# A change to a kernel

A Trainium2 kernel in raw Bass. Each change is traced through the code before it is run; then its result is given, and at the end why.

## The inputs

From the reference program:

~~~python
D_MODEL = 1024
BATCH = 1
SEQ = 512
DEPTH = 2
N_MIXERS = 2
D_FF = 4 * D_MODEL
NORM_EPS = 1e-6
GLA_HEADS = 4
GLA_DK = D_MODEL // 2 // GLA_HEADS
GLA_DV = D_MODEL // GLA_HEADS
GLA_GATE_RANK = 16
GLA_TAU = 16.0
GLA_CHUNK = 64
GLA_IN = 2 * GLA_HEADS * GLA_DK + 2 * D_MODEL + GLA_GATE_RANK
DIFF_HEADS = 8
DIFF_DH = D_MODEL // DIFF_HEADS // 2
DIFF_DV = 2 * DIFF_DH
DIFF_IN = 3 * D_MODEL
ROPE_THETA = 500000.0
ROPE_DIM = DIFF_DH // 4
Q_BLOCK = 128
N_GLA = (DEPTH + 1) // 2
N_DIFF = DEPTH // 2
DEPTH_2 = 1
CHUNK = 64
A_HEADS = 4
A_HEAD_DIM = 128
A_WIDTH = A_HEADS * A_HEAD_DIM
A_KV_RANK = 128
IDX_HEADS = 8
IDX_DIM = 64
TOPK_MAX = 256
B_HEADS = 4
B_KEY_DIM = 128
B_VAL_DIM = 128
B_WIDTH = B_HEADS * B_VAL_DIM
B_FORGET = B_HEADS * B_KEY_DIM
D_MIX = A_WIDTH + B_WIDTH
REL_BUCKETS = 32
REL_MAX_DIST = 256
DEEPNORM_ALPHA = (2.0 * DEPTH_2) ** 0.25
DEEPNORM_BETA = (8.0 * DEPTH_2) ** -0.25
LN_EPS = 1e-5
RMS_EPS = 1e-6
_drawn_inputs = setup_inputs
def setup_inputs(seed=0):
    out = dict(first_inputs(seed))
    for name, value in second_inputs(seed + 1).items():
        if name != "x":
            out[name + "_2"] = value
    return out
def setup_inputs(seed=0):
    import zlib
    import numpy as np
    out = dict(_drawn_inputs(seed))
    spreads = {}
    factors = {'gla_b_a': 4.622,
     'gla_b_r': 8.0,
     'gla_norm_g': 5.562,
     'diff_subln_g': 5.791,
     'w_uk_2': 3.377,
     'kv_norm_g_2': 8.0,
     'rel_bias_2': 8.0,
     'lb_logits_2': 5.344,
     'hgrn_norm_g_2': 5.994,
     'ln_b_2': 2.869}
    for name, (base, spread) in spreads.items():
        noise = np.random.default_rng([zlib.crc32(name.encode()), seed]).standard_normal(out[name].shape)
        drawn = base * np.exp(spread * noise) if base else spread * noise
        out[name] = __import__('jax').numpy.asarray(drawn.astype(out[name].dtype))
    for name, factor in factors.items():
        out[name] = (out[name] * factor).astype(out[name].dtype)
    return out
~~~

## The kernel

This version passes the check below. Parts that the changes do not touch are left out, as marked.

~~~python
import math
from contextlib import ExitStack
import numpy as np
import concourse.bass as bass
from concourse import mybir
F = mybir.dt.float32
R = mybir.dt.float32r
I32 = mybir.dt.int32
U32 = mybir.dt.uint32
ALU = mybir.AluOpType
ACT = mybir.ActivationFunctionType
AX = mybir.AxisListType
# ... lines 13 to 43 left out
class Signals:
# ... lines 45 to 57 left out
    def done(self, name, *key):
# ... lines 59 to 61 left out
        return self.count_up(of, name, key, 1, self.engine, self.order)
    def landed(self, name, *key):
        return self.count_up("dma_" + name, name, key, 16, "", 0)
    def count_up(self, of, name, key, by, engine, order):
        self.count[of] = n = self.count.get(of, 0) + by
        was = self.table.setdefault((name, key), (of, n, engine, order))
        assert was == (of, n, engine, order), (name, key)
        return self.sem(of), by
    def at(self, name, *key):
        return (name, key) + self.table.get((name, key), ("", 0, "", 0))
# ... lines 72 to 74 left out
class Engine:
    def __init__(self, op, sig, real):
        self.op, self.sig, self.real, self.value, self.order = op, sig, real, {}, {}
    def wait_ge(self, *events):
        if not self.real:
            return
        for name, key, of, value, engine, order in events:
            assert value > 0, (name, key)
# ... lines 83 to 88 left out
class Ring:
# ... lines 90 to 93 left out
    def take(self, key, *ends):
        i = self.n % len(self.bufs)
        self.n += 1
        self.place[key] = i
        before, self.ends[i] = self.ends.get(i, self.first), ends
        return self.bufs[i], [self.sig.at(*e) for e in before]
    def buf(self, key):
        return self.bufs[self.place.get(key, 0)]
def block_size(b):
    return 16 if b == 0 else 72 if b == TWO + 4 else 128
FIRST = 7
BANKS = {0: 0, 1: 2, 2: 3, 3: 4, 4: 5, 5: 6, 6: 1}
THIRD = {MLP0 + 2: 7, DIFF + 2: 7, DIFF_WO + 3: 8, MLP1 + 2: 9, TWO + 2: 9}
def raw_of(b):
    return b if b < FIRST else b % 3
def slot_of(b):
    if b >= TWO_WO + 3:
        return b - TWO_WO + 7
    return THIRD.get(b, b if b < FIRST else (b - sum(b > n for n in THIRD)) % 3)
# ... lines 113 to 116 left out
for _b in range(FIRST, TWO_WO + 3):
# ... lines 118 to 122 left out
def raw_before(b):
    return {FIRST: 1, FIRST + 1: 2, FIRST + 2: 0}.get(b, b - 3)
# ... lines 125 to 133 left out
def due(tasks, n):
    return [(kind, a, n - first) for first, kind, a, steps in tasks if 1 <= n - first <= steps]
GLA_TASKS = []
for _h in range(4):
    _n = 1 + 6 * _h
    _first = [6, 6, 8, 8, 7, 6, 6] if _h == 0 else [_n, _n + 1, _n + 2, _n + 3, _n + 3, _n + 4, _n + 5]
    GLA_TASKS += [(_first[0], "v", (_h, 0), 1), (_first[1], "v", (_h, 1), 1), (_first[2], "ks", _h, 1)]
    GLA_TASKS += [(_first[3], "head", _h, 4)] + ([(_first[4], "gates", _h + 1, 1)] if 0 < _h < 3 else [])
    GLA_TASKS += [(_first[5], "r", (_h, 0), 1), (_first[6], "r", (_h, 1), 1)]
# ... lines 143 to 153 left out
for _b in list(range(FIRST, GLA_WO + 6)) + list(range(MLP0, MLP0 + 64)):
# ... lines 155 to 157 left out
def top_rounds():
    left, out = {}, {}
    for n in range(6, 28):
# ... lines 161 to 163 left out
        for _ in range(2 if 10 <= n <= 12 else 3):
            i = max(left, key=lambda i: left[i] and 16 + left[i] - (6 if i == 3 and left[i] < 13 else 0))
# ... lines 166 to 170 left out
def build(nc, D, out):
    ctx = ExitStack()
    with ctx:
# ... lines 174 to 319 left out
        def sync_program(e):
            def weights(b):
# ... lines 322 to 324 left out
                if b >= FIRST:
# ... lines 326 to 356 left out
            for b in range(FIRST, FIRST + 3):
                weights(b)
            for b in range(FIRST, MLP0):
# ... lines 360 to 413 left out
        def pe_program(e):
            mm = e.op.matmul
            def open_block(b):
                e.wait_ge(at("w_hi", b))
# ... lines 418 to 420 left out
                elif b >= FIRST:
# ... lines 422 to 488 left out
            def sum_over_rows(key, src, ready):
                to, free = TB.take(key, ("rows_ln", key))
                e.wait_ge(ready, *free)
                mm(to, ones[:], src, start=True, stop=True).then_inc(*done("rows", key))
# ... lines 493 to 561 left out
            def gla_tick(n):
                for kind, a, step in due(GLA_TASKS, n):
                    if kind == "v":
                        to, free = TB.take(("gv",) + a, ("g_v",) + a)
                        e.wait_ge(at("evac_a", GLA + 6 * a[0] + a[1]), at("con"), *free)
                        turned(to, TA.buf(("gv",) + a)).then_inc(*done("g_vt", *a))
                    elif kind == "ks":
                        to, free = TB.take(("gk", a), ("g_ks", a))
                        e.wait_ge(at("g_kst", a), *free)
                        turned(to, TD.buf(("kst", a))).then_inc(*done("g_kt", a))
                    elif kind == "head" and step == 1:
                        gla_scores(a)
                        gla_states(a, 0)
                    elif kind == "head" and step == 2:
                        gla_states(a, 4)
                    elif kind == "head" and step == 3:
                        gla_out(a)
                    elif kind == "head":
                        sum_over_rows(("g", a), TA.buf(("gs", a, 0)), at("g_ss", a))
            gla_gates(0)
            for b in range(FIRST, GLA_WO):
# ... lines 583 to 585 left out
                gla_tick(b)
                if b == FIRST + 1:
# ... lines 588 to 600 left out
            wo(GLA_WO, 6, lambda k: at("o_lo", GLA_WO, k), lambda n: gla_tick(GLA_WO + n))
# ... lines 602 to 639 left out
            def diff_turn(h, *blocks):
                key = ("dp", h, blocks[0])
                to, free = TB.take(key, ("d_pT", h, blocks[0]))
# ... lines 643 to 662 left out
            def diff_tick(n):
                for kind, a, step in due(DIFF_TASKS, n):
# ... lines 665 to 867 left out
            def two_tick(n):
                for kind, a, step in due(TWO_TASKS, n):
# ... lines 870 to 924 left out
        def act_program(e):
            act = e.op.activation
            def w_hi(b):
                if b >= BLOCKS:
                    return
                m = block_size(b)
                e.wait_ge(at(f"raw{raw_of(b)}", b))
                if b > TWO_WO + 3:
                    e.wait_ge(at("proj", TWO_WO - 1))
                elif b == TWO_WO + 3:
                    e.wait_ge(at("r_o", 3))
                elif b == DIFF_WO + 3:
                    e.wait_ge(at("d_sc", 7, 1))
                elif b >= FIRST and b not in THIRD:
                    e.wait_ge(at("proj", SLOT_BEFORE[b]))
                act(WH[slot_of(b)][:, :, 0:m], RAWS[raw_of(b)][:, 0:8 * m].rearrange("p (k m) -> p k m", k=8),
                    ACT.Copy).then_inc(*done("w_hi", b))
            def w_next(b):
                for n in NEXT_WEIGHTS.get(b, ()):
                    w_hi(n)
# ... lines 945 to 956 left out
            def rstd(src, ready, to, key, eps=0):
                e.wait_ge(ready, at("eps"))
                act(to, src, ACT.Ln, scale=1.0 / 1024, bias=epsb[:, eps:eps + 1]).then_inc(*done("rln", *key))
                e.wait_ge(at("rln", *key))
                act(to, to, ACT.Exp, scale=-0.5).then_inc(*done("rstd", *key))
            def rstd_half(i, s):
                rstd(TB.buf(("stat", i, s))[:, HALF[s]], at("stat", i, s), RS[:, HALF[s]], (i, s))
            def rows_rstd(key, to, n, *signal):
                e.wait_ge(at("rows", key))
                act(to, TB.buf(key), ACT.Ln, scale=1.0 / n, bias=epsb[:, 0:1]).then_inc(*done("rows_ln", key))
                e.wait_ge(at("rows_ln", key))
# ... lines 968 to 1009 left out
            def copied(b, key, *ends, scale=1.0):
                to, free = TA.take(key, *ends)
                e.wait_ge(at("proj", b), *free)
                act(to, bank(b), ACT.Copy, scale=scale).then_inc(*done("evac_a", b))
            def silu_exp(b, key, ends, bias=0.0):
                to, free = TA.take(key, ends)
                e.wait_ge(at("proj", b), *free)
                act(to, bank(b), ACT.Exp, scale=-1.0, bias=bias).then_inc(*done("s_exp", b))
            def silu_inverse(b, key):
                s = TA.buf(key)
# ... lines 1020 to 1027 left out
                to, free = TA.take(("sq", 0, j), ("stat", 0, j))
                e.wait_ge(at(f"x{j // 2}", j // 2), *free)
                act(to, X[:, j, :], ACT.Square).then_inc(*done("sq", 0, j))
            e.wait_ge(at("c_row"))
            act(cs, CPS, ACT.Exp, scale=-1.0).then_inc(*done("c_exp"))
            square_first(0)
            square_first(1)
            e.wait_ge(at("c_one"))
            act(cs, cs, ACT.Ln).then_inc(*done("c_ln"))
            e.wait_ge(at("c_ln"))
            act(cs, cs, ACT.Exp, scale=-1.0).then_inc(*done("c_inv"))
            for j in range(2, 8):
                square_first(j)
            w_hi(1)
            w_hi(0)
            rstd(PS[:, 7, :], at("stat", 0, 7), RS[:], (0,))
            for j in range(8):
                h_tile(j)
                if j < 5:
                    w_hi(j + 2)
            def gates_first(h):
                a1, free = TA.take(("ga1", h), ("g_en", h), ("g_td", h))
                e.wait_ge(at("z", h), *free)
                act(a1, Z(h), ACT.Abs, bias=V("b_a", h)).then_inc(*done("g_abs", h))
                e.wait_ge(at("g_abs", h))
                act(a1, a1, ACT.Exp, scale=-1.0).then_inc(*done("g_e", h))
                e.wait_ge(at("g_e", h))
                act(a1, a1, ACT.Ln, bias=1.0).then_inc(*done("g_ln", h))
            def gates_then(h):
                a1, a2 = TA.buf(("ga1", h)), TD.buf(("ga2", h))
                EB, EN, EK = (EX[:, h % 2, i, :] for i in range(3))
                e.wait_ge(at("g_scan", h))
                if h > 1:
                    e.wait_ge(at("evac_d", GLA + 6 * (h - 2) + 3), at("g_dec", h - 2))
                act(EB, a1, ACT.Exp, scale=1.0 / 16).then_inc(*done("g_eb", h))
                act(EN, a1, ACT.Exp, scale=-1.0 / 16).then_inc(*done("g_en", h))
                e.wait_ge(at("g_td", h))
                act(EK, a2, ACT.Exp, scale=-1.0 / 16).then_inc(*done("g_ek", h))
            def core_free(h):
                if h > 1:
                    e.wait_ge(at("g_o", h - 2), at("g_y", h - 2, 1))
            def gla_tick(n):
                for kind, a, step in due(GLA_TASKS, n):
                    if kind == "v":
                        h, v = a
                        e.wait_ge(at("g_vt", *a))
                        core_free(h)
                        act(gvT[:, h % 2, :, v * 128:(v + 1) * 128], four(TB.buf(("gv",) + a)),
                            ACT.Copy).then_inc(*done("g_v", *a))
                    elif kind == "ks":
                        e.wait_ge(at("g_kt", a))
                        core_free(a)
                        act(ksT[:, a % 2, :], TB.buf(("gk", a)), ACT.Copy).then_inc(*done("g_ks", a))
                    elif kind == "gates":
                        gates_then(a)
                    elif kind == "r":
                        silu_inverse(GLA + 6 * a[0] + 4 + a[1], ("r",) + a)
                    elif kind == "head" and step == 3:
                        for v in range(2):
                            to, free = TA.take(("gs", a, v), *([("g_y", a, 1)] if v == 0 else [("o_lo", GLA_WO, 2 * a)]))
                            e.wait_ge(at("g_o", a), *free)
                            act(to, PS[:, 6 + v, :], ACT.Square).then_inc(*done("g_sq", a, v))
                    elif kind == "head" and step == 4:
                        rows_rstd(("g", a), TA.buf(("gs", a, 0)), 256, "g_rs", a)
                        for v in range(2):
                            o_hi(GLA_WO, 2 * a + v, TA.buf(("gs", a, 1)) if v == 0 else TD.buf(("gs2", a)), at("g_y", a, v))
            def gla_evac(b):
                h, j = divmod(b - GLA, 6)
                if j < 2:
                    copied(b, ("gv", h, j), ("g_vt", h, j))
                elif j > 3:
                    v = j - 4
                    silu_exp(b, ("r", h, v), ("g_r", h, v), nbr[:, 2 * h + v:2 * h + v + 1])
                    core_free(h)
                    act(rg[:, h % 2, v, :], bank(b), ACT.Identity, bias=V("b_r", 2 * h + v)).then_inc(*done("evac_a", b))
            e.wait_ge(at("proj", 0))
            act(al[:], bank(0)[0:16, :], ACT.Copy).then_inc(*done("evac_a", 0))
            gla_evac(1)
            w_hi(FIRST)
            gla_evac(2)
# ... lines 1108 to 1116 stand in the diff
                    gates_first(b // 6 + 1)
                gla_tick(b)
                if b == FIRST + 1:
                    gates_first(1)
                elif b == FIRST + 2:
                    gates_then(1)
                w_next(b)
            for n in range(6):
                gla_tick(GLA_WO + n)
            for j in range(7):
                w_next(GLA_WO + j)
                square(1, j)
            def hidden(first, g, c):
                b = first + 16 * g + c
                to, free = TA.take(("relu", b), ("o_hi", first + 16 * g, c), ("m_sq", b))
                e.wait_ge(at("proj", b), *free)
                act(to, bank(b), ACT.Relu).then_inc(*done("evac_a", b))
                e.wait_ge(at("evac_a", b))
                if g:
                    e.wait_ge(at("proj", first + 16 * g - 1))
                act(Oh[:, c, :], to, ACT.Square).then_inc(*done("o_hi", first + 16 * g, c))
            def angles(step):
                if step == 4:
                    ang, nn = WK[:, 0, :], WK[:, 1, :]
                    e.wait_ge(at("ang"))
                    act(RSn[:], ang, ACT.Sin).then_inc(*done("sin"))
                    e.wait_ge(at("ang2"))
                    act(RC[:], nn, ACT.Sin).then_inc(*done("cos"))
                    e.op.preload_act_table_set("natural_log_exp_and_others")
                elif step == 5:
                    e.wait_ge(at("lam_sum"))
                    act(lam2[:, 2:4], lam2[:, 0:2], ACT.Exp).then_inc(*done("lam_exp"))
            def rel_copies(step):
                h = step - 5
                if 0 <= h <= 4:
                    to, free = TA.take(("rel", h), (f"scr{h}", h))
                    e.wait_ge(at("rel_pe", h), *free)
                    act(to, TB.buf(("rel", h)), ACT.Copy).then_inc(*done("rel_copy", h))
                if step == 7:
                    e.wait_ge(at("lb_d"))
                    act(lb2[:, 1:3, :], lb2[:, 1:3, :], ACT.Exp).then_inc(*done("lb_exp"))
            def mlp(first, i, extra):
                border(i)
                for g in range(4):
                    for c in range(8):
                        b = first + 16 * g + c
                        hidden(first, g, c)
                        if g == 0:
                            extra(c)
                        w_next(b)
                    for d in range(8):
                        b = first + 16 * g + 8 + d
                        if g == 0:
                            extra(8 + d)
                        if b not in SPLIT:
                            w_next(b)
                        if g == 3 and d < 7:
                            square(i + 1, d)
            mlp(MLP0, 1, angles)
            border(2)
            def diff_exp(h, *blocks):
                for i in blocks:
                    L, sl = 128 * (i + 1), dst[:, (h * 4 + i) % 8, :]
                    e.wait_ge(at("d_max", h, blocks[-1]))
                    for m in range(2):
                        to, free = WA.take((f"p{m}", h, i), ("d_p", h, i) if m == 0 else ("d_pt", h, i or 2))
                        e.wait_ge(*free)
                        act(to[:, 0:L], SCORES(i)[:, m, :], ACT.Exp, bias=sl[:, m:m + 1],
                            accum_out=sl[:, 2 + m:3 + m]).then_inc(*done("d_exp", h, i, m))
            def diff_copy(h, i):
                to, free = WA.take(("pT", h, i), ("d_o", h, i))
                L = 256 if i == 1 else T
                e.wait_ge(at("d_pt", h, i), *free)
                act(to[:, 0:L], TB.buf(("dp", h, i))[:, 0:L], ACT.Copy).then_inc(*done("d_pT", h, i))
            def diff_values(h):
                e.wait_ge(at("d_vt", h))
                if h > 2:
                    e.wait_ge(at("d_o", h - 3, 1))
                act(dvT[:, h % 3], four(TB.buf(("dv", h))), ACT.Copy).then_inc(*done("d_v", h))
            def diff_square(h):
# ... lines 1197 to 1206 left out
            def diff_tick(n):
                for kind, a, step in due(DIFF_TASKS, n):
# ... lines 1209 to 1249 left out
            w_hi(DIFF_WO + 3)
# ... lines 1251 to 1340 left out
            def two_tick(n):
                for kind, a, step in due(TWO_TASKS, n):
# ... lines 1343 to 1370 left out
            for n, (kind, h) in enumerate(ORDER_2):
# ... lines 1372 to 1406 left out
                if n == 28:
                    w_hi(TWO_WO + 3)
            for n in range(30, 38):
                two_tick(n)
            for b in range(TWO_WO + 4, BLOCKS):
                w_hi(b)
# ... lines 1413 to 1417 left out
        def dve_program(e):
            tt, ts, stt = e.op.tensor_tensor, e.op.tensor_scalar, e.op.scalar_tensor_tensor
            def w_lo(b):
# ... lines 1421 to 1423 left out
                e.wait_ge(at("w_hi", b))
# ... lines 1425 to 1486 left out
                e.wait_ge(at("proj", b), at("mod", layer, t + j))
                stt(X[:, j, :], bank(b), gates_of[first][:, j:j + 1], X[:, j, :], ALU.mult,
                    ALU.add).then_inc(*done("evac_d", b))
            def residual_half(first, b, s):
                layer, t = gate_mod[first]
                x = X[:, 7, HALF[s]]
                e.wait_ge(at("proj", b) if s else at("half", b), at("mod", layer, t + 7))
                stt(x, half(b, s), gates_of[first][:, 7:8], x, ALU.mult, ALU.add).then_inc(*done("evac_d", b, s))
            def o_lo(stage, k, src, before=None):
                e.wait_ge(at("o_hi", stage, k))
                tt(Ol[:, k, :], src, Oh[:, k, :].bitcast(F), ALU.subtract).then_inc(*done("o_lo", stage, k))
            def one_more(b, key):
                s = TA.buf(key)
                e.wait_ge(at("s_exp", b))
                ts(s, s, 1e18, 1.0, ALU.min, ALU.add).then_inc(*done("s_one", b))
            cs = TMD[:].rearrange("p a t -> p (a t)")
            e.op.memset(ones[:], 1.0).then_inc(*done("one"))
            e.wait_ge(at("c_exp"))
            ts(cs, cs, 1e18, 1.0, ALU.min, ALU.add).then_inc(*done("c_one"))
            e.wait_ge(at("c_inv"))
            tt(CB[:], CPS, cs, ALU.mult).then_inc(*done("cact"))
            e.wait_ge(at("vec"))
            ts(nbr[:], V("b_r", 0, 8), -1.0, None, ALU.mult).then_inc(*done("nbr"))
            e.op.memset(epsb[:, 0:1], EPS)
            e.op.memset(epsb[:, 1:2], LN_EPS / ALPHA ** 2).then_inc(*done("eps"))
            ada(0)
            ada(1)
            w_lo(1)
            w_lo(0)
            ada(2)
            ada(3)
            x_norm_first(0)
            x_norm_first(1)
            for j in range(8):
                if j < 6:
                    ada(2 * j + 4)
                h_low_first(j)
                if j < 6:
                    x_norm_first(j + 2)
                if j < 5:
                    w_lo(j + 2)
                if j < 6:
                    ada(2 * j + 5)
            def gates_first(h):
                a2, free = TD.take(("ga2", h), ("g_ek", h))
                e.wait_ge(at("g_abs", h), *free)
                ts(a2, Z(h), V("b_a", h), 0.0, ALU.add, ALU.min).then_inc(*done("g_min", h))
            def gates_then(h):
                a1, a2 = TA.buf(("ga1", h)), TD.buf(("ga2", h))
                e.wait_ge(at("g_min", h), at("g_ln", h))
                tt(a2, a2, a1, ALU.subtract).then_inc(*done("g_log", h))
                e.wait_ge(at("g_log", h), at("con"))
                e.op.tensor_tensor_scan(a1, C("scan"), a2, 0.0, ALU.mult, ALU.add).then_inc(*done("g_scan", h))
                e.wait_ge(at("g_scan", h))
                tt(chunks(a2), chunks(a1), chunks(a1)[:, :, 63:64].to_broadcast([P, 8, 64]),
                   ALU.subtract).then_inc(*done("g_td", h))
                e.wait_ge(at("g_eb", h))
                e.op.tensor_copy(gdec[:, h, :], chunks(EX[:, h % 2, 0, :])[:, :, 63]).then_inc(*done("g_dec", h))
            def gla_states(h, n0):
                for n in range(n0, min(n0 + 4, 7)):
                    src = G45.buf(("gst", h, n0, n % 2))[:, (n - n0) // 2 * 256:((n - n0) // 2 + 1) * 256]
                    e.wait_ge(at("g_kv", h, n0, n % 2))
                    if n == 0:
                        if h:
                            e.wait_ge(at("g_o", h - 1))
                        e.op.tensor_copy(GS[:, 0, :], src).then_inc(*done("g_state", h, 0))
                    else:
                        e.wait_ge(at("g_state", h, n - 1), at("g_dec", h))
                        stt(GS[:, n, :], GS[:, n - 1, :], gdec[:, h, n:n + 1], src, ALU.mult,
                            ALU.add).then_inc(*done("g_state", h, n))
            def gla_norm(h):
                b, s1 = h % 2, TA.buf(("gs", h, 0))
                s3, free = TD.take(("gs2", h), ("o_lo", GLA_WO, 2 * h + 1))
                on = [TA.buf(("gs", h, 1)), s3]
                e.wait_ge(at("g_rs", h), at("g_ss", h), *free)
                for v in range(2):
                    stt(on[v], PS[:, 6 + v, :], V("gla_g", v), s1, ALU.mult, ALU.mult).then_inc(*done("g_x", h, v))
                for v in range(2):
                    e.wait_ge(at("g_x", h, v), at("g_r", h, v))
                    tt(on[v], on[v], rg[:, b, v, :], ALU.mult).then_inc(*done("g_y", h, v))
# ... lines 1567 to 1573 stand in the diff
                            e.wait_ge(at("g_o", a - 2))
                        tt(four(sct[:, a % 2, :]), four(TB.buf(("gsc", a))), tri, ALU.mult).then_inc(*done("g_sct", a))
                        gla_states(a, 0)
                    elif kind == "head" and step == 2:
                        gla_states(a, 4)
                    elif kind == "head" and step == 4:
                        gla_norm(a)
                    elif kind == "gates":
                        gates_then(a)
                    elif kind == "r":
                        h, v = a
                        b = GLA + 6 * h + 4 + v
                        e.wait_ge(at("s_inv", b), at("evac_a", b))
                        tt(rg[:, h % 2, v, :], rg[:, h % 2, v, :], TA.buf(("r",) + a), ALU.mult).then_inc(*done("g_r", *a))
            def core_free(h):
                if h > 1:
                    e.wait_ge(at("g_o", h - 2), at("g_y", h - 2, 1))
            def gla_evac(b):
                h, j = divmod(b - GLA, 6)
                if j == 2:
                    kst, free = TD.take(("kst", h), ("g_kt", h))
                    e.wait_ge(at("proj", b), at("g_ek", h), *free)
                    tt(kst, bank(b), EX[:, h % 2, 2, :], ALU.mult).then_inc(*done("g_kst", h))
                    core_free(h)
                    tt(ki[:, h % 2, :], bank(b), EX[:, h % 2, 1, :], ALU.mult).then_inc(*done("evac_d", b))
                elif j == 3:
                    e.wait_ge(at("proj", b), at("g_eb", h))
                    core_free(h)
                    stt(qd[:, h % 2, :], bank(b), 128.0 ** -0.5, EX[:, h % 2, 0, :], ALU.mult,
                        ALU.mult).then_inc(*done("evac_d", b))
                elif j > 3:
                    one_more(b, ("r", h, j - 4))
            w_lo(FIRST)
            gates_first(0)
            w_lo(FIRST + 1)
            gates_then(0)
            w_lo(FIRST + 2)
            for b in (3, 4, 6, 5):
# ... lines 1612 to 1622 stand in the diff
            for n in range(6):
                gla_tick(GLA_WO + n)
            for j in range(7):
                residual(GLA_WO, GLA_WO + j, j)
                slot(GLA_WO + j)
            def hidden(first, g, c):
                b, r = first + 16 * g + c, TA.buf(("relu", first + 16 * g + c))
                q, free = TD.take(("q", b), ("o_lo", first + 16 * g, c))
                e.wait_ge(at("evac_a", b), *free)
                tt(q, r, r, ALU.mult).then_inc(*done("m_sq", b))
                e.wait_ge(at("m_sq", b))
                if g:
                    e.wait_ge(at("proj", first + 16 * g - 1))
                o_lo(first + 16 * g, c, q)
            def angles(step):
                ang, nn = WK[:, 0, :], WK[:, 1, :]
                if step == 1:
                    e.wait_ge(at("pos"))
                    e.op.tensor_copy(ang, posi[:]).then_inc(*done("ang_mid", 0))
                    e.wait_ge(at("ang_mid", 0))
                    ts(ang, ang, C("freq"), None, ALU.mult).then_inc(*done("ang_mid", 1))
                    e.wait_ge(at("ang_mid", 1))
                    ts(nn, ang, 1.0 / TWO_PI, 12582912.0, ALU.mult, ALU.add).then_inc(*done("ang_mid", 2))
                    e.wait_ge(at("ang_mid", 2))
                    ts(nn, nn, -12582912.0, None, ALU.add).then_inc(*done("ang_mid", 3))
                elif step == 2:
                    for n, c in enumerate((C1, C2, C3)):
                        e.wait_ge(at("ang_mid", 3 + n))
                        stt(ang, nn, -c, ang, ALU.mult, ALU.add).then_inc(*done("ang_mid", 4 + n))
                elif step == 3:
                    e.wait_ge(at("ang_mid", 6))
                    ts(ang, ang, 3.1415925, -3.1415925, ALU.min, ALU.max).then_inc(*done("ang"))
                    e.wait_ge(at("ang"))
                    stt(nn, ang, -1.0, ang, ALU.mult, ALU.max).then_inc(*done("ang_mid", 7))
                    e.wait_ge(at("ang_mid", 7))
                    ts(nn, nn, -1.0, math.pi / 2, ALU.mult, ALU.add).then_inc(*done("ang2"))
                elif step == 4:
                    l4 = lamb[:].rearrange("p (a b d) -> p a b d", a=2, b=2)
                    e.wait_ge(at("lam"))
                    tt(l4[:, :, 0, :], l4[:, :, 0, :], l4[:, :, 1, :], ALU.mult).then_inc(*done("ang_mid", 8))
                    e.wait_ge(at("ang_mid", 8))
                    e.op.reduce_sum(lam2[:, 0:2], l4[:, :, 0, :], axis=AX.X).then_inc(*done("lam_sum"))
                elif step == 5:
                    e.wait_ge(at("lam_exp"))
                    tt(lam2[:, 4:5], lam2[:, 3:4], lam2[:, 2:3], ALU.subtract).then_inc(*done("ang_mid", 9))
                    e.wait_ge(at("ang_mid", 9))
                    ts(nlam, lam2[:, 4:5], -LAMBDA_INIT, None, ALU.add).then_inc(*done("nlam"))
                    ts(subg, V("sub_g"), 1.0 - LAMBDA_INIT, None, ALU.mult).then_inc(*done("subg"))
            def lower_bounds(step):
                if step == 6:
                    l0, l1 = V("lb", 0, 4), V("lb", 4, 4)
                    e.wait_ge(at("proj", MLP1 - 1))
                    tt(lb2[:, 0, :], l0, l1, ALU.max).then_inc(*done("lb_mid", 0))
                    e.wait_ge(at("lb_mid", 0))
                    tt(lb2[:, 1, :], l0, lb2[:, 0, :], ALU.subtract)
                    tt(lb2[:, 2, :], l1, lb2[:, 0, :], ALU.subtract).then_inc(*done("lb_d"))
                    ts(MK[0], C("adm"), -1.0, -NEG, ALU.mult, ALU.min).then_inc(*done("mask", 0))
                elif step == 7:
                    e.wait_ge(at("lb_exp"))
                    tt(lb2[:, 3, :], lb2[:, 1, :], lb2[:, 2, :], ALU.add).then_inc(*done("lb_mid", 1))
                    e.wait_ge(at("lb_mid", 1))
                    e.op.reciprocal(lb2[:, 3, :], lb2[:, 3, :]).then_inc(*done("lb_mid", 2))
                    e.wait_ge(at("lb_mid", 2))
                    tt(lb2[:, 4, :], lb2[:, 1, :], lb2[:, 3, :], ALU.mult).then_inc(*done("lb_mid", 3))
                    e.wait_ge(at("lb_mid", 3))
                    ts(oml, lb, -1.0, 1.0, ALU.mult, ALU.add)
                    ts(noml, lb, 1.0, None, ALU.subtract).then_inc(*done("lb_n"))
            def mlp(first, i, extra):
                border(i, first - 8)
                for g in range(4):
                    for c in range(8):
                        b = first + 16 * g + c
                        hidden(first, g, c)
                        if g == 0:
                            extra(c)
                        slot(b)
                    for d in range(8):
                        b = first + 16 * g + 8 + d
                        if b not in SPLIT:
                            residual(first, b, d)
# ... lines 1703 to 1743 left out
            def diff_tick(n):
                for kind, a, step in due(DIFF_TASKS, n):
# ... lines 1746 to 1877 left out
            def two_tick(n):
                for kind, a, step in due(TWO_TASKS, n):
# ... lines 1880 to 1948 left out
        def pool_program(e):
# ... lines 1950 to 2014 left out
            for n in range(38):
                for kind, a, step in due(TWO_TASKS, n):
# ... lines 2017 to 2100 left out
~~~

## The check

Each version is built for the chip and then run in the instruction-level simulator with its race detector on. The run must end, and the outputs must be finite and agree with the reference within bounds. A version can fail by a data race, a semaphore race, a deadlock, NaN or inf, wrong values, a read of memory that it has not written, or a refusal by the build. The simulator fills memory that was never written with NaN and refuses most reads of bytes that still belong to an earlier tile. The race detector takes semaphore waits and drains, with what follows from them, as order. Queue order serves between TensorE's matmuls and transposes, except in the row-tile case below; on another engine it does not order a compute instruction's write after an earlier compute instruction's read, whatever the distance. It also counts as data races, when nothing orders them, two engines on one PSUM bank and 32-partition quadrant, reads included; two matmuls from different row tiles of one tiling mode into one bank and quadrant; and two Pool instructions in which different Q7 cores both read or both write the same 16 partitions, the cores being counted from each operand's start partition. A wait on an engine's compute instruction covers its earlier compute instructions. Most reads of SBUF or PSUM bytes last written under another tensor's name are refused, padding included.

## Change 1, to the kernel above

~~~diff
--- before.py
+++ after.py
@@ -1108,9 +1108,9 @@
             gla_evac(6)
             gates_first(0)
             w_hi(FIRST + 1)
+            w_hi(FIRST + 2)
             gates_then(0)
             gla_evac(5)
-            w_hi(FIRST + 2)
             for b in range(FIRST, GLA_WO):
                 gla_evac(b)
                 if b in (10, 16):
@@ -1567,7 +1567,7 @@
                 for v in range(2):
                     o_lo(GLA_WO, 2 * h + v, on[v])
             def gla_tick(n):
-                for kind, a, step in due(GLA_TASKS, n):
+                for kind, a, step in sorted(due(GLA_TASKS, n), key=lambda task: (task[0], task[2]) != ("head", 2)):
                     if kind == "head" and step == 1:
                         e.wait_ge(at("g_sc", a))
                         if a > 1:
@@ -1612,11 +1612,13 @@
                 gla_evac(b)
             for b in range(FIRST, GLA_WO):
                 if b == FIRST + 2:
+                    gla_tick(b)
                     gates_then(1)
                 gla_evac(b)
                 if b in (10, 16):
                     gates_first(b // 6 + 1)
-                gla_tick(b)
+                if b != FIRST + 2:
+                    gla_tick(b)
                 if b == FIRST + 1:
                     gates_first(1)
                 slot(b)
~~~

### Trace

1. Hunks.
   - ACT: `w_hi(FIRST + 2)`, that is w_hi(9), moves ahead of `gates_then(0)` and `gla_evac(5)`. It touches RAWS[0], WH slot 9 % 3 = 0 and the signal w_hi(9).
   - DVE `gla_tick`: the task ("head", step 2) sorts first, so `gla_states(a, 4)` can pass others. It touches GS, the G45 reads and g_state.
   - DVE loop: at b = 9, `gla_tick(9)` runs before `gates_then(1)` and `gla_evac(9)`; other b keep their order. It touches sct[:, 0], GS and TB, against ga1/ga2 and gdec[:, 1].

2. Task times, from `1 <= n - first <= steps`. Head 0 has firsts [6,6,8,8,7,6,6]: v and r at 7, ks at 9, head steps at 9 to 12. Head 1 has firsts 7,8,9,10,10,11,12: v at 8 and 9, ks at 10, head at 11 to 14, gates(2) at 11, r at 12 and 13. Head 2: head at 17 to 20, r at 18 and 19. Head 3: head at 23 to 26, r at 24 and 25.

3. ACT hunk: can w_hi(9) block? It waits for raw0 of block 9 and `at("proj", SLOT_BEFORE[b])`. Slot 0 was last held by block 0, since blocks below 7 have slots of their own. The preceding `gla_evac(6)` already needs proj(6), and the first projections do not use the gates. `raw_before(9)` is 0, whose readers w_hi(0) and w_lo(0) are issued far earlier. DVE waits for g_eb(0) inside `gates_then(0)`, and ACT reaches it after waits that need nothing further from DVE. No cycle appears. The sync lines between are left out.

4. Does w_hi(9) completing earlier remove cover for the exponentials? DVE `w_lo(9)` no longer implies g_ek(0). The readers name their own events: kst has `at("g_ek", h)`, which also covers the earlier g_en, and qd has `at("g_eb", h)`. The ga2 buffer's reuse carries ("g_ek", h) as its end. Cover stays.

5. DVE at b = 9: the tick contains head 0 step 1 only, as v and ks have no DVE branch. It waits for g_sc(0), then g_kv(0,0,·). On PE, tick 9 does ks 0 (g_kst(0), from evac 3), then scores and states. ki and qd of head 0 come from evac 3 and 4, before the loop. ACT tick 9 copies ks 0 before its own `gates_then(1)`, and v of head 0 was copied at tick 7. So nothing visible on that path needs g_scan(1) or evac_d(9). proj(9) needs w_lo(9), issued before the loop. g_dec(0) is in `gates_then(0)`.

6. Could the swap change ring placement? `gla_tick(9)` takes no TD buffer, and `gates_then` only calls `buf`. The kst(1) take in `gla_evac(9)` follows ga2(1) as before. Slots are the same. Signal values are renumbered through `count_up` in emission order, so events keep meaning their own instruction. The tick needs the tri constant, and `at("con")` was waited for in `gates_then(0)`.

7. Sorting trips: n = 10 holds only head 0 step 2 for DVE. n = 18 and n = 24 pair step 2 with r(2,0) and r(3,0), which already followed it, and a stable sort keeps that. Only n = 12 changes: from gla_norm(0), gla_states(1,4), r(1,0) to states, norm, r.

8. Deadlock at n = 12? DVE waits for g_kv(1,4,·). PE first does `sum_over_rows(("g", 0), …)`, needing g_ss(0); no DVE branch makes it, its writer is left out, and its input squares come from ACT at tick 11. TB ends in sight are g_v, g_ks, rows_ln and g_sct, none from gla_norm. ksT and gvT of head 1 come from ACT ticks 8 to 10. ACT blocks at `at("g_y", 0, 0)` only after rows_rstd, and PE's states do not need what follows. DVE then frees it.

9. Data at n = 12: states write GS[4..6] of head 1. Head 0's reads by PE are closed by `e.wait_ge(at("g_o", h - 1))` at step 1 of head 1. gla_norm uses PS banks 6 and 7, the gs buffers and rg[:, 0], all disjoint. g_state(1,6) no longer implies g_x(0,·), so gla_out(1) at n = 13 must itself wait before overwriting banks 6 and 7. Its lines are left out, and no printed line shows such a wait missing.

10. Weighing: every printed dependence survives. The riskiest new access is the earlier GS write of head 1 against gla_out(0), closed by the g_o(h - 1) wait. The remaining doubt is the unseen bank 6/7 reuse wait. The forecast is a pass.

Verdict before the run: it passes the check (chance of passing: 82 in 100).

### Result

The version passed the check. It also gave the right result on a Trainium2 chip.

## Why change 1 passed

A near version deadlocked:

~~~text
DeadlockException: Deadlock detected!
simulate(): machine quiescent with 67 timeline(s) still parked — deadlock:
  core 0 I-10746: parked on SemWait { wait: SyncWait { sync_type: semaphore, id: 168, ant_name: Some("silu_act"), wait_mode: sem_ge_imm, wait_value: Some(10), wait_reg: None }, receive_overhead_ns: 7 }
  core 0 I-120: parked on SemWait { wait: SyncWait { sync_type: semaphore, id: 192, ant_name: Some("w_lo"), wait_mode: sem_ge_imm, wait_value: Some(16), wait_reg: None }, receive_overhead_ns: 0 }
[cut]
~~~

From that version to this one:

~~~diff
--- before.py
+++ after.py
@@ -1568,5 +1568,5 @@
                     o_lo(GLA_WO, 2 * h + v, on[v])
             def gla_tick(n):
-                for kind, a, step in sorted(due(GLA_TASKS, n), key=lambda task: task[0] == "head" and task[2] == 4):
+                for kind, a, step in sorted(due(GLA_TASKS, n), key=lambda task: (task[0], task[2]) != ("head", 2)):
                     if kind == "head" and step == 1:
                         e.wait_ge(at("g_sc", a))
~~~

The risky place is DVE tick 12, where head 0 step 4, head 1 step 2 and r(1,0) are due.

ACT keeps the list order. It calls `o_hi(..., at("g_y", a, v))` for head 0 first, and only afterwards reaches `silu_inverse` for r(1,0). So ACT needs DVE's `gla_norm(0)`, the writer of g_y(0, v), before it can give s_inv.

On DVE the r branch waits for `at("s_inv", b)`. DVE must therefore run `gla_norm(0)` before r(1,0). The key `(task[0], task[2]) != ("head", 2)` moves only `gla_states(1, 4)` forward. The stable sort leaves norm ahead of r.

The near version's key, `task[0] == "head" and task[2] == 4`, put norm last, after r(1,0). DVE then waits for s_inv and ACT waits for g_y: a cycle. The message shows a wait on `silu_act` for 10, likely the s_inv wait, and one on `w_lo` for 16, likely a consequence of DVE having stopped. The message does not name the pair.

The states may go first because PE issues them without needing g_y in any printed line. The rule comes from the code: each engine takes its program in order, and a wait must not stand ahead of what its own signal needs. The near version on a chip: not run.

The trace in hindsight. The forecast was right. Steps 7 and 8 decided it: step 7 found that only n = 12 changes order, to "states, norm, r", and step 8 followed the DVE wait for g_kv(1,4,·) against ACT's block on g_y(0,0).



The trace did not test r(1,0) against norm, the pair that locks in the near version. It kept their order without saying that s_inv comes after g_y on ACT, and ranked the GS write as riskiest instead.

Steps 3, 8 and 9 leaned on left-out lines: the sync program, the writer of g_ss and `gla_out`. The pass settles in the simulator that these caused no hang and no race over banks 6 and 7.

To carry over. When the tasks of one tick are reordered on one engine, compare the new order with the other engine's order for the same tick. A task whose input that engine makes only after waiting for a second task must stay behind the second task.
